# Two-layer transformer trunk with gated feed-forward, windowed attention and pooling

A Trainium2 kernel in raw Bass, and a series of changes to it. Each change is traced through the code, then its result is given.

The kernel runs two layers over 256 tokens, held as two tiles of 128 rows in `resid`; each layer is a gated feed-forward stage, a mixing stage and a second feed-forward stage. SP loads weight units into the three slots of `w_raw`; ScalarE rounds each unit into `w_hi` and VectorE writes the remainder into `w_lo`, so that PE can form float32 products from high and low parts. PE transposes `resid` into PSUM, projects it, and sums the down and output products in `ps` banks 2 to 5, which VectorE adds back to `resid`. GpSimd computes the reciprocal norms and gathers the attention bias through a DRAM scratch. Every engine runs its own program, and explicit semaphores with running counts order the slots, PSUM banks and SBUF buffers between them.

## The inputs

The reference program's inputs, by name, type and shape:

~~~text
x: float32 [1, 256, 1024]
ffn1_norm: float32 [2, 1024]
ffn1_w_gate: float32 [2, 1024, 2816]
ffn1_w_up: float32 [2, 1024, 2816]
ffn1_w_down: float32 [2, 2816, 1024]
mix_norm: float32 [2, 1024]
w_in: float32 [2, 1024, 2048]
rpb: float32 [2, 8, 15, 31]
w_pool: float32 [2, 4, 128, 128]
pool_scale: float32 [2, 512]
w_out: float32 [2, 1024, 1024]
ffn2_norm: float32 [2, 1024]
ffn2_w_gate: float32 [2, 1024, 2816]
ffn2_w_up: float32 [2, 1024, 2816]
ffn2_w_down: float32 [2, 2816, 1024]
final_norm: float32 [1024]
~~~

## The kernel

This version passes the check below. Parts that the changes do not touch are left out, as marked.

~~~python
from contextlib import ExitStack
import concourse.bass as bass
from concourse import mybir
D_MODEL = 1024
SEQ = 256
DEPTH = 2
GRID_W = 64
N_HEADS = 8
HEAD_DIM = 64
WIN_ROWS = 8
WIN_COLS = 16
D_ATTN = N_HEADS * HEAD_DIM
POOL_WINDOWS = (2, 4, 8, 16)
N_GROUPS = len(POOL_WINDOWS)
POOL_FROM = 128 - max(POOL_WINDOWS) // 2
D_FF = 2816
RMS_EPS = 1e-6
P = 128
TT = SEQ // P
KT = D_MODEL // P
ROWS = SEQ // GRID_W
FC = 256
N_FF_CHUNKS = D_FF // FC
LAST = N_FF_CHUNKS - 1
UNIT = 2048
HALF = UNIT // 2
HALF_TILE = 64
BANK = 512
SLOTS = 3
DELTAS = ROWS + 2
STAGES = 3
WARM_UP = 8
GATHER_FROM = 2
PAGE_PAD = 480
FF1 = dict(g=(0, 1), d=2, stage=0)
FF2 = dict(g=(2, 0), d=1, stage=2)
MIX_SLOTS = [1, 2, 0, 2, 0, 1, 2, 0, 1, 2, 0, 1]
MIX_LOADS = [0, 1, 2, 5, 3, 4, 6, 7, 8, 9, 10, 11]
# ... lines 39 to 51 left out
BEFORE, PER_LAYER = unit_counts()
# ... lines 53 to 55 left out
def trunk(nc, x, ffn1_norm, ffn1_w_gate, ffn1_w_up, ffn1_w_down, mix_norm, w_in, rpb, w_pool,
# ... lines 57 to 60 left out
    ACT = mybir.ActivationFunctionType
    ALU = mybir.AluOpType
    ctx = ExitStack()
    with ctx:
        def sb(name, shape, dt=F32):
            return ctx.enter_context(nc.sbuf_tensor(name, shape, dt))
        def sem(name):
            return ctx.enter_context(nc.semaphore(name))
# ... lines 69 to 108 left out
        inv_sum = sb("inv_sum", [P, N_HEADS, TT])
        bias_dram = nc.dram_tensor("bias_scratch", [DEPTH, P, N_HEADS * DELTAS * GRID_W], F32,
                                   kind="Internal").ap()
        ps = ctx.enter_context(nc.psum_tensor("ps", [P, 8, BANK], F32))
        def acc(t, dh):
            return ps[:, 2 + 2 * t + dh, :]
        def xt_bank(t, h):
            return 6 if h == 0 else 2 + 2 * t
        def xt_halves(t, h):
            return ps[:, xt_bank(t, h):xt_bank(t, h) + 2, 0:4 * HALF_TILE].rearrange(
                "p b (k c) -> p k b c", c=HALF_TILE)
        def diff_t(g):
            return z[:, g // 2, 1, (g % 2) * SEQ:(g % 2 + 1) * SEQ]
        raw_ready = [sem(f"raw_ready{s}") for s in range(SLOTS)]
        hi_ready = [sem(f"hi_ready{s}") for s in range(SLOTS)]
        lo_ready = [sem(f"lo_ready{s}") for s in range(SLOTS)]
        g0_used = sem("g0_used")
# ... lines 126 to 184 left out
        def raw_count(slot, n):
            return 32 * n + 32 if slot == FF1["d"] else 32 * n
        def unit_no(layer, stage, slot, k):
            return layer * PER_LAYER[slot] + (BEFORE[stage][slot] + k)
        def mix_number(layer, j):
            return unit_no(layer, 1, MIX_SLOTS[j], MIX_SLOTS[:j].count(MIX_SLOTS[j]))
        def chunk_no(layer, ff, i):
            return layer * (2 * N_FF_CHUNKS) + ((ff["stage"] // 2) * N_FF_CHUNKS + i)
        def first_unit(layer, ff, a):
            return ff["g"][a], unit_no(layer, ff["stage"], ff["g"][a], 0)
        def gt_no(layer, ff, i):
            return layer * (2 * (N_FF_CHUNKS + 1)) + ((ff["stage"] // 2) * (N_FF_CHUNKS + 1) + i)
        def down_no(layer, ff, i):
            return layer * (2 * LAST) + ((ff["stage"] // 2) * LAST + i)
        block = ctx.enter_context(nc.Block())
        @block.sync
        def _(sp):
            def wait_raw_free(slot, n):
                sp.wait_ge(lo_ready[slot], 4 * n + 1)
# ... lines 204 to 211 left out
            def load_down(layer, ff, weights, i, slot, k):
                wait_raw_free(slot, unit_no(layer, ff["stage"], slot, k))
                dst = w_raw[slot][:, :].rearrange("p (k c) -> p k c", k=2)
                for kt in range(2):
                    src = weights[2][bass.ds(layer, 1), bass.ds(i * FC + kt * P, P), :]
                    sp.dma_start(dst[:, kt, :], src.rearrange("o p c -> p (o c)")
                                 ).then_inc(raw_ready[slot], 16)
            def load_first(layer, ff, weights):
                def quarter(a, k0, k1, q):
                    slot = ff["g"][a]
                    dst = w_raw[slot][:, :].rearrange("p (k m c) -> p k m c", k=4, m=2)
                    for m, w in enumerate(weights[:2]):
                        src = w[layer, a * 512 + k0 * P:a * 512 + k1 * P, 0:FC]
                        sp.dma_start(dst[:, k0:k1, m, :], src.rearrange("(k p) c -> p k c", p=P)
                                     ).then_inc(first_raw[q], 16)
                sp.dma_start(resid[:, 0, 0:512], x[0, 0:P, 0:512]).then_inc(x_half_loaded, 16)
                quarter(0, 0, 1, 0)
                sp.dma_start(resid[:, 0, 512:], x[0, 0:P, 512:]).then_inc(x_loaded[0], 16)
                for k in range(1, 4):
                    quarter(0, k, k + 1, k)
                sp.dma_start(resid[:, 1, :], x[0, P:2 * P, :]).then_inc(x_loaded[1], 16)
                quarter(1, 0, 2, 4)
                quarter(1, 2, 4, 5)
# ... lines 235 to 239 left out
                with sp.Fori(2, N_FF_CHUNKS) as i:
                    load_gate_up(layer, ff, weights, i, 0)
                    load_gate_up(layer, ff, weights, i, 1)
                    load_down(layer, ff, weights, i - 1, ff["d"], i - 1)
                load_down(layer, ff, weights, LAST, ff["g"][0], N_FF_CHUNKS)
            def load_mix(layer):
                for j in MIX_LOADS:
                    slot = MIX_SLOTS[j]
                    wait_raw_free(slot, mix_number(layer, j))
                    if j < 8:
                        c, a = (0, 1, 3, 2)[j // 2], j % 2
                        dst = w_raw[slot][:, :].rearrange("p (k c) -> p k c", k=4)
                        src = w_in[bass.ds(layer, 1), a * 512:(a + 1) * 512, c * 512:(c + 1) * 512]
                        src = src.rearrange("o (k p) c -> p (o k) c", p=P)
                        step = 2
                    else:
                        kt = (4, 6, 0, 2)[j - 8]
                        dst = w_raw[slot][:, :].rearrange("p (k c) -> p k c", k=2)
                        src = w_out[bass.ds(layer, 1), kt * P:(kt + 2) * P, :]
                        src = src.rearrange("o (k p) c -> p (o k) c", p=P)
                        step = 1
                    for h in (1, 0):
                        sp.dma_start(dst[:, h * step:(h + 1) * step, :],
                                     src[:, h * step:(h + 1) * step, :]
                                     ).then_inc(raw_ready[slot], 16)
# ... lines 265 to 277 left out
        def _(pool):
# ... lines 279 to 282 left out
            def rstd_of(number):
                for t in range(TT):
                    pool.wait_ge(sq_ready[t], number + 1)
                    nc.gpsimd.tensor_tensor(mean_eps[:, t:t + 1], mean_sq[:, t:t + 1],
                                            eps[:, :], ALU.add).then_inc(mean_ready, 1)
                    pool.wait_ge(mean_ready, number * TT + (t + 1))
                    nc.gpsimd.tensor_tensor(rstd[:, t, :], mean_eps[:, t:t + 1],
                                            minus_half[:, :], ALU.pow).then_inc(rstd_ready[t], 1)
                    pool.wait_ge(rstd_ready[t], number + 1)
                    nc.gpsimd.tensor_tensor(rstd_scaled[:, t, :],
                                            rstd[:, t, :].to_broadcast([P, 2]),
                                            rstd_factors[:, :], ALU.mult
                                            ).then_inc(scaled_ready[t], 1)
            rpb_row = 2 * WIN_COLS - 1
            rpb_head = (2 * WIN_ROWS - 1) * rpb_row
            scratch = bias_dram.rearrange("l p (h e) -> l p h e", h=N_HEADS)
            def gather_rows(layer, ff, number):
                for i in range(N_HEADS):
                    pool.wait_ge(g0_used, chunk_no(layer, ff, i + GATHER_FROM) + 1)
                    for rq in range(P // GRID_W):
                        first = ((number * N_HEADS + i) * rpb_head
                                 + (WIN_ROWS - 3 - rq) * rpb_row + WIN_COLS - 1)
                        src = bass.AP(rpb.tensor, first,
                                      [[rpb_row, DELTAS], [-1, GRID_W], [1, GRID_W]])
                        pool.dma_start(
                            scratch[number, rq * GRID_W:(rq + 1) * GRID_W, i, :]
                            .rearrange("p (d c) -> d p c", d=DELTAS), src
                        ).then_inc(bias_rows_loaded, 16)
            def load_bias(layer, after):
                pool.wait_ge(g0_used, chunk_no(layer, FF1, after) + 1)
                pool.wait_ge(bias_rows_loaded, 16 * 2 * N_HEADS * (layer + 1))
                pool.dma_start(bias[:, :, :, :].rearrange("p h d c -> p (h d c)"),
                               bias_dram[layer, :, :]).then_inc(bias_loaded, 16)
            pool.wait_ge(eps_ready, 1)
            rstd_of(0)
            gather_rows(0, FF1, 0)
            load_bias(0, N_HEADS + GATHER_FROM)
            rstd_of(1)
            rstd_of(2)
            gather_rows(0, FF2, 1)
            rstd_of(3)
            load_bias(1, 5)
            rstd_of(4)
            rstd_of(5)
            last = STAGES * DEPTH
            pool.wait_ge(sq_ready[0], last + 1)
            nc.gpsimd.tensor_tensor(mean_eps[:, 0:1], mean_sq[:, 0:1], eps[:, :], ALU.add
                                    ).then_inc(mean_ready, 1)
            pool.wait_ge(mean_ready, last * TT + 1)
            nc.gpsimd.tensor_tensor(rstd[:, 0, :], mean_eps[:, 0:1], minus_half[:, :], ALU.pow
                                    ).then_inc(rstd_ready[0], 1)
            pool.wait_ge(tail_mean_ready, 1)
            nc.gpsimd.tensor_tensor(rstd[:, 1, :], mean_eps[:, 1:2], minus_half[:, :], ALU.pow
                                    ).then_inc(rstd_ready[1], 1)
        @block.scalar
        def _(act):
# ... lines 339 to 342 left out
            load_gain(0)
            act.dma_start(ident[:, :], identity).then_inc(ident_loaded, 16)
            for j in (1, 2):
                load_gain(j)
# ... lines 347 to 355 left out
            def load_tables():
# ... lines 357 to 359 left out
                act.dma_start(final_gain[:, :],
                              final_norm.rearrange("(o n) -> o n", o=1).to_broadcast([P, D_MODEL])
                              ).then_inc(tables_loaded, 16)
            def split_hi(slot, n, used=None, gains_of=None, halves=(0, 1)):
                if 0 in halves:
                    act.wait_ge(raw_ready[slot], raw_count(slot, n))
                    if used:
                        act.wait_ge(*used)
                for h in halves:
                    if gains_of is None:
                        part = slice(h * HALF, (h + 1) * HALF)
                        nc.scalar.activation(w_hi[slot][:, part], w_raw[slot][:, part], ACT.Copy
                                             ).then_inc(hi_ready[slot], 2)
                        continue
                    for k in range(2 * h, 2 * h + 2):
                        part = slice(k * BANK, (k + 1) * BANK)
                        stage, layer, first = gains_of
                        g = gains[:, stage, layer, first + k:first + k + 1]
                        nc.scalar.activation(w_hi[slot][:, part], w_raw[slot][:, part], ACT.Copy,
                                             scale=g).then_inc(hi_ready[slot], 1)
            def squares(number, t):
                if number == 0:
                    act.wait_ge(x_loaded[t], 16)
                    if t == 0:
                        act.wait_ge(x_half_loaded, 16)
                else:
                    act.wait_ge(resid_ready[t], 2 * number)
                nc.scalar.activation(normed[:, t, :], resid[:, t, :], ACT.Square,
                                     scale=D_MODEL ** -0.5, accum_out=mean_sq[:, t:t + 1]).then_inc(sq_ready[t], 1)
            def store_xt_hi(number, t, h):
                act.wait_ge(xt_ready, number * 4 + (2 * t + h + 1))
                nc.scalar.activation(
                    xt_hi[:, t, 4 * h:4 * h + 4, :].rearrange("p k (b c) -> p k b c", b=2),
                    xt_halves(t, h), ACT.Copy).then_inc(xt_hi_ready, 1)
            def norm(layer, stage, late, late_used):
                number = layer * STAGES + stage
                for h in range(2):
                    store_xt_hi(number, 0, h)
                split_hi(*late, used=late_used, gains_of=(stage, layer, 4))
                squares(number, 0)
                for h in range(2):
                    store_xt_hi(number, 1, h)
                squares(number, 1)
            def first_hi(q, a, k):
                slot = FF1["g"][a]
# ... lines 405 to 409 left out
            def first_norm():
                store_xt_hi(0, 0, 0)
                act.wait_ge(gains_stored, 1)
                for k in range(2):
                    first_hi(k, 0, k)
                store_xt_hi(0, 0, 1)
                for k in range(2, 4):
                    first_hi(k, 0, k)
                for h in range(2):
                    store_xt_hi(0, 1, h)
                squares(0, 0)
                for k in range(4):
                    first_hi(4 + k // 2, 1, k)
                squares(0, 1)
                act.wait_ge(gains_stored, 2)
            def store_gt_hi(layer, ff, i):
                act.wait_ge(gt_ready, gt_no(layer, ff, i) + 1)
                nc.scalar.activation(gt_hi[:, 0, :, :, :], ps[:, 6, :], ACT.Copy
                                     ).then_inc(gt_hi_ready, 1)
            def store_last_gt_hi(layer, ff, t):
                act.wait_ge(gt_ready, gt_no(layer, ff, LAST + t) + 1)
                nc.scalar.activation(gt_hi[:, 1, :, t, :],
                                     ps[:, t, 0:FC].rearrange("p (k q) -> p k q", k=2),
                                     ACT.Copy).then_inc(gt_hi_ready, 1)
            def silu_of(layer, ff, i, t):
                act.wait_ge(gu_ready[t], chunk_no(layer, ff, i) + 1)
                nc.scalar.activation(silu[:, t, :], ps[:, t, 0:FC], ACT.Silu, scale=rstd[:, t, :]
                                     ).then_inc(silu_ready[t], 1)
# ... lines 438 to 447 left out
            def ff_stage(layer, ff, following=None):
                for t in range(TT):
                    act.wait_ge(scaled_ready[t], layer * STAGES + (ff["stage"] + 1))
                silu_of(layer, ff, 0, 0)
                unit_g0(layer, ff, 1)
                silu_of(layer, ff, 0, 1)
                unit_g1(layer, ff, 1)
                with act.Fori(1, LAST) as i:
                    unit_down(layer, ff, i - 1)
                    store_gt_hi(layer, ff, i - 1)
                    silu_of(layer, ff, i, 0)
                    unit_g0(layer, ff, i + 1)
                    silu_of(layer, ff, i, 1)
                    unit_g1(layer, ff, i + 1)
                if ff is FF1:
                    load_params(layer)
                    if layer == 0:
                        load_tables()
                unit_down(layer, ff, LAST - 1)
                store_gt_hi(layer, ff, LAST - 1)
                silu_of(layer, ff, LAST, 0)
                unit_g0(layer, ff, N_FF_CHUNKS, gained=False)
                silu_of(layer, ff, LAST, 1)
                store_last_gt_hi(layer, ff, 0)
                if following:
                    following()
                store_last_gt_hi(layer, ff, 1)
            def mix_unit(layer, j):
                b = mix_before(j)
                if b is None:
                    used = None
                elif b >= 8:
                    used = (w_out_used, layer * 3 + (b - 7))
                elif b % 2 == 0:
                    used = (z_used, layer * 4 + (b // 2 + 1))
                else:
                    used = (z_ready, layer * 8 + (b + 1))
                split_hi(MIX_SLOTS[j], mix_number(layer, j), used,
                         gains_of=(1, layer, 4 * (j % 2)) if j < 8 else None)
            def store_qp(layer, c, t):
                act.wait_ge(z_ready, layer * 8 + (2 * c + t + 1))
                nc.scalar.activation(z[:, t, c, :], ps[:, t, :], ACT.Copy,
                                     scale=rstd_scaled[:, t, 1:2] if c == 0 else rstd[:, t, :]
                                     ).then_inc(z_qp_stored, 1)
            def exps(layer, h):
                act.wait_ge(max_ready, layer * N_HEADS + (h + 1))
                for t in range(TT):
                    done = nc.scalar.activation(
# ... lines 496 to 498 left out
            def store_probs_t(layer, h):
                act.wait_ge(probs_t_ready, layer * N_HEADS + (h + 1))
                nc.scalar.activation(scores[:, h, :, :].rearrange("p t c -> p (t c)"),
                                     ps[:, 6 + h % 2, :], ACT.Copy).then_inc(probs_t_stored, 1)
            def mix_stage(layer):
                mix_unit(layer, 2)
                for t in range(TT):
                    act.wait_ge(scaled_ready[t], layer * STAGES + 2)
                store_qp(layer, 0, 0)
                store_qp(layer, 0, 1)
                mix_unit(layer, 3)
                mix_unit(layer, 5)
                for h in range(2):
                    act.wait_ge(qk_t_ready, layer * 4 + (h + 1))
                    nc.scalar.activation(q_t[:, 2 * h:2 * h + 2, :, :], ps[:, 6 + h, :], ACT.Copy
                                         ).then_inc(q_t_stored, 1)
                mix_unit(layer, 4)
                mix_unit(layer, 6)
                store_qp(layer, 2, 0)
                exps(layer, 0)
                exps(layer, 1)
                mix_unit(layer, 7)
                exps(layer, 2)
# ... lines 522 to 537 left out
                for g in range(N_GROUPS):
                    act.wait_ge(pooled_ready, layer * 2 + (g // 2 + 1))
                    nc.scalar.activation(
                        xt_hi[:, :, 4 + g, :],
                        ps[:, 4 + g // 2, (g % 2) * SEQ:(g % 2 + 1) * SEQ]
                        .rearrange("p (t q) -> p t q", t=TT),
                        ACT.Copy, scale=pool_scale_sb[:, g:g + 1]).then_inc(pooled_hi_ready, 1)
                mix_unit(layer, 10)
                for b in range(2):
# ... lines 547 to 567 left out
            for h in range(2):
                part = slice(h * BANK, (h + 1) * BANK)
                act.wait_ge(resid_ready[1], 2 * (STAGES * DEPTH - 1) + h + 1)
                nc.scalar.activation(z[:, 1, h, :], resid[:, 1, part], ACT.Square,
                                     scale=D_MODEL ** -0.5, accum_out=half_sq[:, h:h + 1]
                                     ).then_inc(half_sq_ready[h], 1)
            act.wait_ge(rstd_ready[1], STAGES * DEPTH + 1)
            act.wait_ge(gained_ready, 1)
            nc.scalar.activation(normed[:, 1, 0:BANK], z[:, 1, 2, :], ACT.Copy, scale=rstd[:, 1, :]
                                 ).then_inc(out_ready[1][0], 1)
        @block.vector
        def _(dve):
            nc.vector.memset(zeros[:, :].bitcast(F32), 0.0).then_inc(zeros_ready, 1)
            for slot in range(SLOTS):
                nc.vector.memset(seeds[:, slot:slot + 1], 0.0).then_inc(lo_ready[slot], 1)
            def split_lo(slot, n, gains_of=None, halves=(0, 1)):
                for h in halves:
                    if gains_of is None:
                        part = slice(h * HALF, (h + 1) * HALF)
                        dve.wait_ge(hi_ready[slot], 4 * n + (2 * h + 2))
                        nc.vector.tensor_tensor(w_lo[slot][:, part], w_raw[slot][:, part],
                                                w_hi[slot][:, part].bitcast(F32), ALU.subtract
                                                ).then_inc(lo_ready[slot], 2)
                        continue
                    for k in range(2 * h, 2 * h + 2):
                        part = slice(k * BANK, (k + 1) * BANK)
                        dve.wait_ge(hi_ready[slot], 4 * n + (k + 1))
                        stage, layer, first = gains_of
                        g = gains[:, stage, layer, first + k:first + k + 1]
                        nc.vector.scalar_tensor_tensor(
                            w_lo[slot][:, part], w_raw[slot][:, part], g,
                            w_hi[slot][:, part].bitcast(F32), ALU.mult, ALU.subtract
                        ).then_inc(lo_ready[slot], 1)
            def add_to_residual(number, t, h):
                part = slice(h * BANK, (h + 1) * BANK)
                dve.wait_ge(acc_ready[t], 2 * (number - 1) + h + 1)
                nc.vector.tensor_tensor(resid[:, t, part], acc(t, h), resid[:, t, part],
                                        ALU.add).then_inc(resid_ready[t], 1)
            def store_xt_lo(number, t, h):
                dve.wait_ge(xt_hi_ready, number * 4 + (2 * t + h + 1))
                nc.vector.tensor_tensor(
                    xt_lo[:, t, 4 * h:4 * h + 4, :].rearrange("p k (b c) -> p k b c", b=2),
                    xt_halves(t, h),
                    xt_hi[:, t, 4 * h:4 * h + 4, :].bitcast(F32)
                    .rearrange("p k (b c) -> p k b c", b=2), ALU.subtract
                ).then_inc(xt_lo_ready, 1)
            def norm(layer, stage, late, early=None):
                number = layer * STAGES + stage
                for h in range(2):
                    add_to_residual(number, 0, h)
                if early:
                    split_lo(*early, gains_of=(stage, layer, 0))
                for h in range(2):
                    store_xt_lo(number, 0, h)
                for h in range(2):
                    add_to_residual(number, 1, h)
                split_lo(*late, gains_of=(stage, layer, 4))
                for h in range(2):
                    store_xt_lo(number, 1, h)
            def store_gains(n, first, last):
                dve.wait_ge(gains_t_ready, n)
                nc.vector.tensor_copy(
                    gains[:, first:last, :, :].rearrange("p j l k -> p (j l k)"),
                    ps[:, 1, first * DEPTH * KT:last * DEPTH * KT]).then_inc(gains_stored, 1)
            def first_norm():
                slots = FF1["g"]
                store_xt_lo(0, 0, 0)
                split_lo(slots[0], 0, gains_of=(0, 0, 0), halves=(0,))
                store_xt_lo(0, 0, 1)
                store_gains(2, 1, STAGES)
                split_lo(slots[0], 0, gains_of=(0, 0, 0), halves=(1,))
                for h in range(2):
                    store_xt_lo(0, 1, h)
                split_lo(slots[1], 0, gains_of=(0, 0, 4))
            def gate(layer, ff, i, t):
                dve.wait_ge(silu_ready[t], chunk_no(layer, ff, i) + 1)
                nc.vector.scalar_tensor_tensor(gated[:, t, :], ps[:, t, FC:2 * FC],
                                               rstd_scaled[:, t, 0:1], silu[:, t, :], ALU.mult, ALU.mult
                                               ).then_inc(gated_ready[t], 1)
            def store_gt_lo(layer, ff, i):
                dve.wait_ge(gt_hi_ready, gt_no(layer, ff, i) + 1)
                nc.vector.tensor_tensor(
                    gt_lo[:, 0, :, :, :].rearrange("p k t q -> p (k t q)"), ps[:, 6, :],
                    gt_hi[:, 0, :, :, :].rearrange("p k t q -> p (k t q)").bitcast(F32),
                    ALU.subtract).then_inc(gt_lo_ready, 1)
            def store_last_gt_lo(layer, ff, t):
                dve.wait_ge(gt_hi_ready, gt_no(layer, ff, LAST + t) + 1)
                nc.vector.tensor_tensor(
                    gt_lo[:, 1, :, t, :], ps[:, t, 0:FC].rearrange("p (k q) -> p k q", k=2),
                    gt_hi[:, 1, :, t, :].bitcast(F32), ALU.subtract).then_inc(gt_lo_ready, 1)
            def unit(layer, ff, slot, k, gains_from=None):
                split_lo(slot, unit_no(layer, ff["stage"], slot, k),
                         gains_of=None if gains_from is None else (ff["stage"], layer, gains_from))
            def ff_stage(layer, ff, following=None):
                g0, g1 = ff["g"]
                for t in range(TT):
                    dve.wait_ge(scaled_ready[t], layer * STAGES + (ff["stage"] + 1))
                gate(layer, ff, 0, 0)
                unit(layer, ff, g0, 1, gains_from=0)
                gate(layer, ff, 0, 1)
                unit(layer, ff, g1, 1, gains_from=4)
                with dve.Fori(1, LAST) as i:
                    unit(layer, ff, ff["d"], i - 1)
                    store_gt_lo(layer, ff, i - 1)
                    gate(layer, ff, i, 0)
                    unit(layer, ff, g0, i + 1, gains_from=0)
                    gate(layer, ff, i, 1)
                    unit(layer, ff, g1, i + 1, gains_from=4)
                unit(layer, ff, ff["d"], LAST - 1)
                store_gt_lo(layer, ff, LAST - 1)
                gate(layer, ff, LAST, 0)
                unit(layer, ff, g0, N_FF_CHUNKS)
                gate(layer, ff, LAST, 1)
                store_last_gt_lo(layer, ff, 0)
                if following:
                    following()
                store_last_gt_lo(layer, ff, 1)
            def mix_unit(layer, j, halves=(0, 1)):
                split_lo(MIX_SLOTS[j], mix_number(layer, j),
                         gains_of=(1, layer, 4 * (j % 2)) if j < 8 else None, halves=halves)
# ... lines 688 to 691 left out
            def add_bias(layer, h):
                dve.wait_ge(scores_ready, layer * N_HEADS + (h + 1))
                nc.vector.memset(wait_mark[:, :], 0.0)
                for t in range(TT):
                    done = nc.vector.tensor_tensor_reduce(
# ... lines 697 to 700 left out
                done.then_inc(biased_ready, 1)
                dve.wait_ge(biased_ready, layer * N_HEADS + (h + 1))
                nc.vector.tensor_scalar(neg_max[:, h, :], row_max[:, h, :], -1.0, None, ALU.mult
                                        ).then_inc(max_ready, 1)
# ... lines 705 to 715 left out
            def mix_stage(layer):
# ... lines 717 to 725 left out
                for t in range(TT):
                    dve.wait_ge(scaled_ready[t], layer * STAGES + 2)
                mix_unit(layer, 5)
                store_kv(layer, 1, 0)
# ... lines 730 to 762 left out
                for g in range(N_GROUPS):
                    if g % 2 == 0:
                        dve.wait_ge(pooled_hi_ready, layer * N_GROUPS + (g + 2))
                    nc.vector.scalar_tensor_tensor(
# ... lines 767 to 769 left out
                        pool_scale_sb[:, g:g + 1], xt_hi[:, :, 4 + g, :].bitcast(F32),
                        ALU.mult, ALU.subtract).then_inc(pooled_lo_ready, 1)
                mix_unit(layer, 10)
                for b in range(2):
                    dve.wait_ge(heads_t_hi_ready, layer * 2 + (b + 1))
                    nc.vector.tensor_tensor(
                        xt_lo[:, :, 2 * b:2 * b + 2, :],
                        ps[:, b, :].rearrange("p (g t q) -> p t g q", g=2, t=TT),
                        xt_hi[:, :, 2 * b:2 * b + 2, :].bitcast(F32), ALU.subtract
                    ).then_inc(heads_t_lo_ready, 1)
                mix_unit(layer, 11)
                unit(layer, FF2, FF2["g"][0], 0, gains_from=0)
            store_gains(1, 0, 1)
            dve.wait_ge(gains_stored, 1)
            for layer in range(DEPTH):
                if layer == 0:
                    first_norm()
                    dve.wait_ge(gains_stored, 2)
                else:
                    norm(layer, 0, first_unit(layer, FF1, 1), early=first_unit(layer, FF1, 0))
                ff_stage(layer, FF1, following=lambda: mix_unit(layer, 0))
                dve.wait_ge(params_loaded, layer * 32 + 32)
                norm(layer, 1, (MIX_SLOTS[1], mix_number(layer, 1)))
                dve.wait_ge(tables_loaded, 48)
# ... lines 794 to 821 left out
        def _(pe):
# ... lines 823 to 834 left out
            def wait_split(slot, n, quarters):
                pe.wait_ge(lo_ready[slot], 4 * n + (quarters + 1))
            def project_in(bank, t, slots, numbers, used, before={}, after={}):
                for kt in range(KT):
                    a, k = kt // 4, kt % 4
# ... lines 840 to 848 left out
                    if t == TT - 1 and kt == 3:
                        last.then_inc(used, 1)
                    if kt in after:
                        after[kt]()
                return last
            def project_first(bank, slots, numbers, number):
                for a in range(2):
                    slot = slots[a]
                    pe.wait_ge(xt_hi_ready, number * 4 + (a + 1))
                    for k in range(4):
                        wait_split(slot, numbers[a], k + 1)
                        cols = slice(k * BANK, (k + 1) * BANK)
                        hi_products(ps[:, bank, :], xt_hi[:, 0, 4 * a + k, :],
                                    w_hi[slot][:, cols], w_lo[slot][:, cols], a + k == 0)
                    pe.wait_ge(xt_lo_ready, number * 4 + (a + 1))
                    for k in range(4):
                        if (a, k) == (1, 0):
                            transpose_resid(number, 1)
                        last = nc.tensor.matmul(ps[:, bank, :], xt_lo[:, 0, 4 * a + k, :],
                                                w_hi[slot][:, k * BANK:(k + 1) * BANK],
                                                start=False, stop=(a, k) == (1, 3))
                return last
# ... lines 871 to 877 left out
            def transpose_resid(number, t):
                for h in range(2):
                    if number == 0:
                        pe.wait_ge(*((x_half_loaded, 16) if (t, h) == (0, 0) else (x_loaded[t], 16)))
                    else:
                        pe.wait_ge(resid_ready[t], number * 2 + (h - 1))
                    if t == 1:
                        pe.wait_ge(xt_lo_ready, number * 4 + (h + 1))
                    for k in range(4):
                        c = (4 * h + k) * P
                        for b in range(2):
                            rows = slice(b * HALF_TILE, (b + 1) * HALF_TILE)
                            to = slice(k * HALF_TILE, (k + 1) * HALF_TILE)
                            last = nc.tensor.transpose(ps[:, xt_bank(t, h) + b, to],
                                                       resid[rows, t, c:c + P], ident[rows, rows])
                    last.then_inc(xt_ready, 1)
            def gate_up(layer, ff, i, t, before={}):
                numbers = [unit_no(layer, ff["stage"], s, i) for s in ff["g"]]
                return project_in(t, t, ff["g"], numbers, g0_used, before)
            def transpose_gated(layer, ff, i):
                for t in range(TT):
                    pe.wait_ge(gated_ready[t], chunk_no(layer, ff, i) + 1)
                    for k in range(2):
                        last = nc.tensor.transpose(ps[:, 6, (k * TT + t) * P:(k * TT + t + 1) * P],
                                                   gated[:, t, k * P:(k + 1) * P], ident[:, :])
                last.then_inc(gt_ready, 1)
            def transpose_last_gated(layer, ff, t):
                pe.wait_ge(gated_ready[t], chunk_no(layer, ff, LAST) + 1)
                for k in range(2):
                    last = nc.tensor.transpose(ps[:, t, k * P:(k + 1) * P],
                                               gated[:, t, k * P:(k + 1) * P], ident[:, :])
                last.then_inc(gt_ready, 1)
            def down(layer, ff, i, t, k, slot, number, wait, start=False, stop=False, parts=(0, 1)):
                buf = 1 if isinstance(i, int) and i >= LAST else 0
                if wait:
                    pe.wait_ge(gt_lo_ready, gt_no(layer, ff, i) + 1)
                return into_acc(t, slot, number, k, gt_hi[:, buf, k, t, :], gt_lo[:, buf, k, t, :],
                                wait, start, stop, parts)
            def first_gate_up():
                for a in range(2):
                    slot = FF1["g"][a]
                    for t in range(TT):
                        if a == 0 and t == 1:
                            transpose_resid(0, 1)
                            pe.wait_ge(gains_stored, 2)
                        for k in range(4):
                            wait_split(slot, 0, k + 1)
                            if k == 0:
                                pe.wait_ge(xt_lo_ready, 2 * t + a + 1)
                            cols = slice(k * BANK, (k + 1) * BANK)
                            last = split_products(
                                [ps[:, t, :]], xt_hi[:, t, 4 * a + k, :], xt_lo[:, t, 4 * a + k, :],
                                [w_hi[slot][:, cols]], [w_lo[slot][:, cols]],
                                (a, k) == (0, 0), (a, k) == (1, 3))
                        if (a, t) == (0, 1):
                            last.then_inc(g0_used, 1)
                        if a == 1:
                            last.then_inc(gu_ready[t], 1)
            def chunk(layer, ff, i, first):
                d = ff["d"]
                for t in range(TT):
                    pe.wait_ge(gated_ready[t], chunk_no(layer, ff, i))
                    gate_up(layer, ff, i, t).then_inc(gu_ready[t], 1)
                    if t == 0:
# ... lines 942 to 946 left out
                last.then_inc(down_used, 1)
            def ff_stage(layer, ff, final=False):
                d = ff["d"]
                number = layer * STAGES + ff["stage"]
                if number == 0:
                    first_gate_up()
                else:
                    project_first(0, ff["g"], [first_unit(layer, ff, a)[1] for a in range(2)], number
                                  ).then_inc(gu_ready[0], 1)
                    gate_up(layer, ff, 0, 1,
                            {0: lambda: pe.wait_ge(xt_lo_ready, number * 4 + 3),
                             4: lambda: pe.wait_ge(xt_lo_ready, number * 4 + 4)}
                            ).then_inc(gu_ready[1], 1)
                chunk(layer, ff, 1, True)
                with pe.Fori(2, LAST) as i:
                    chunk(layer, ff, i, False)
                for t in range(TT):
                    pe.wait_ge(gated_ready[t], chunk_no(layer, ff, LAST))
                    gate_up(layer, ff, LAST, t).then_inc(gu_ready[t], 1)
                    if t == 0:
                        transpose_gated(layer, ff, LAST - 1)
                n = unit_no(layer, ff["stage"], d, LAST - 1)
                m = unit_no(layer, ff["stage"], ff["g"][0], N_FF_CHUNKS)
                for t in range(TT):
                    transpose_last_gated(layer, ff, t)
                    for parts in (((0,), (1,)) if final and t == 1 else ((0, 1),)):
                        for k in range(2):
                            last = down(layer, ff, LAST - 1, t, k, d, n, t == 0, parts=parts)
                        if t == 1 and 1 in parts:
                            last.then_inc(down_used, 1)
                        if t == 1 and not final:
                            transpose_resid(number + 1, 0)
                        for k in range(2):
                            down(layer, ff, LAST + t, t, k, ff["g"][0], m, k == 0 or t == 0,
                                 stop=acc_ready[t] if k == 1 else False, parts=parts)
            def project_z(layer, c, t, before={}, after={}):
                slots = MIX_SLOTS[2 * c:2 * c + 2]
                numbers = [mix_number(layer, 2 * c + a) for a in range(2)]
                project_in(t + 2 * (c % 2), t, slots, numbers, z_used, before, after
                           ).then_inc(z_ready, 1)
# ... lines 987 to 994 left out
            def pair_scores(layer, pair):
                if pair >= 1:
                    pe.wait_ge(biased_ready, layer * N_HEADS + 2 * pair)
                for t in range(TT):
                    for e in range(2):
# ... lines 1000 to 1005 left out
            def wait_probs_t_stored(layer, h):
                pe.wait_ge(probs_t_stored, layer * N_HEADS + (h + 1))
            def transpose_probs(layer, h):
                pe.wait_ge(normalised_ready, layer * N_HEADS + (h + 1))
                if h >= 2:
                    wait_probs_t_stored(layer, h - 2)
# ... lines 1012 to 1029 left out
            def pool_differences(layer, j):
                if j == 0:
                    pe.wait_ge(z_qp_stored, layer * 4 + 4)
                pe.wait_ge(biased_ready, layer * N_HEADS + (N_HEADS - 1 + j))
                for g in (2 * j, 2 * j + 1):
                    for k in range(TT):
# ... lines 1036 to 1048 left out
            def out_tile(layer, t, j, k, wait, start=False, stop=False):
                kt = (4, 6, 0, 2)[j - 8] + k
                return into_acc(t, MIX_SLOTS[j], mix_number(layer, j), k, xt_hi[:, t, kt, :],
                                xt_lo[:, t, kt, :], wait, start, stop)
            def mix_stage(layer):
                number = layer * STAGES + 1
                project_first(0, MIX_SLOTS[0:2], [mix_number(layer, a) for a in range(2)], number
                              ).then_inc(z_ready, 1)
                project_z(layer, 0, 1, {0: lambda: pe.wait_ge(xt_lo_ready, number * 4 + 3),
                                        4: lambda: pe.wait_ge(xt_lo_ready, number * 4 + 4)})
                project_z(layer, 1, 0)
                pe.wait_ge(z_qp_stored, layer * 4 + 2)
                for h in range(2):
# ... lines 1062 to 1072 left out
                def t(h):
                    transpose_probs(layer, h)
# ... lines 1075 to 1106 left out
                        if j == 10 and t == 1:
                            last.then_inc(w_out_used, 1)
                            transpose_resid(number + 1, 0)
            def transpose_gains(j):
                pe.wait_ge(gains_loaded[j], 16)
                rows = DEPTH * KT
                return nc.tensor.transpose(ps[:, 1, j * rows:(j + 1) * rows], gain_rows[j][:, :],
                                           ident[0:rows, 0:rows])
            pe.wait_ge(zeros_ready, 1)
            for n in range(WARM_UP):
                last = nc.tensor.matmul(ps[:, n % 2, :], zeros[:, 0:P], zeros[:, :],
                                        start=True, stop=True)
            last.then_inc(down_used, 1)
            pe.wait_ge(ident_loaded, 16)
            transpose_gains(0).then_inc(gains_t_ready, 1)
            transpose_resid(0, 0)
            pe.wait_ge(gains_stored, 1)
            transpose_gains(1)
            transpose_gains(2).then_inc(gains_t_ready, 1)
            for layer in range(DEPTH):
                ff_stage(layer, FF1)
                mix_stage(layer)
                ff_stage(layer, FF2, final=layer == DEPTH - 1)
_INS = ["x", "ffn1_norm", "ffn1_w_gate", "ffn1_w_up", "ffn1_w_down", "mix_norm", "w_in", "rpb",
        "w_pool", "pool_scale", "w_out", "ffn2_norm", "ffn2_w_gate", "ffn2_w_up", "ffn2_w_down",
        "final_norm"]
def _constants():
# ... lines 1134 to 1139 left out
    col_mask = np.tile(col_mask, (P // GRID_W, 1))
# ... lines 1141 to 1147 left out
def kernel(**inputs):
# ... lines 1149 to 1155 left out
    for name, a in named.items():
        arrays[f"in_{name}_dram"] = a
        args.append(nc.dram_tensor(f"in_{name}_dram", a.shape, mybir.dt.from_np(a.dtype),
                                   kind="ExternalInput").ap())
    args.append(nc.dram_tensor("out_0_dram", (1, SEQ, D_MODEL), mybir.dt.float32,
# ... lines 1161 to 1165 left out
~~~

## The check

Each version is built for the chip and then run in the instruction-level simulator with its race detector on. The run must end, and the outputs must be finite and agree with the reference within bounds. A version can fail by a data race (a PSUM bank conflict among them), a semaphore race, a deadlock, NaN or inf, wrong values, a read of memory that it has not written, or a refusal by the build. The simulator fills memory that was never written with NaN and refuses most reads of bytes that still belong to an earlier tile.

## Change 1, to the kernel above

~~~diff
--- before.py
+++ after.py
@@ -784,7 +784,6 @@
             for layer in range(DEPTH):
                 if layer == 0:
                     first_norm()
-                    dve.wait_ge(gains_stored, 2)
                 else:
                     norm(layer, 0, first_unit(layer, FF1, 1), early=first_unit(layer, FF1, 0))
                 ff_stage(layer, FF1, following=lambda: mix_unit(layer, 0))
~~~

The change removes the Vector engine's own wait for `gains_stored` to reach 2 after `first_norm`. Two things are to be checked: whether every later `split_lo` that reads `gains` for stages 1 and 2 is ordered after the copy in `store_gains(2, 1, STAGES)`, and whether PE writes `ps` bank 1 in `first_gate_up` only after that copy has read it.

The copy in `store_gains(2, 1, STAGES)` fills `gains` for stages 1 and 2 and raises `gains_stored` from 1 to 2. The Trainium skill's page "VectorE: DVE Perf Modes" says that a same-engine read after a write still needs a semaphore. PE passes `pe.wait_ge(gains_stored, 2)` at `a == 0 and t == 1`, and only afterwards raises `gu_ready[0]` with the products of `a == 1`. `silu_of` waits for that count and raises `silu_ready[0]`, and VectorE's `gate(layer, ff, 0, 0)` waits for it in turn. Every `split_lo` for stage 1 or 2 lies behind that gate, so it is ordered after the copy.

In bank 1, `transpose_gains(1)` and `transpose_gains(2)` fill columns 16 to 47, which the copy reads. In `first_gate_up` the products of `t == 0` go to bank 0, and `transpose_resid(0, 1)` writes banks 6, 7, 4 and 5. The first product there into bank 1 belongs to `t == 1`. PE's own wait for 2 stands ahead of it and is kept, so the copy has read the bank by then.

Verdict: it passes the check.

Result: the version passed the check.

## Change 2, to the kernel above

~~~diff
--- before.py
+++ after.py
@@ -24,7 +24,6 @@
 LAST = N_FF_CHUNKS - 1
 UNIT = 2048
 HALF = UNIT // 2
-HALF_TILE = 64
 BANK = 512
 SLOTS = 3
 DELTAS = ROWS + 2
@@ -112,11 +111,6 @@
         ps = ctx.enter_context(nc.psum_tensor("ps", [P, 8, BANK], F32))
         def acc(t, dh):
             return ps[:, 2 + 2 * t + dh, :]
-        def xt_bank(t, h):
-            return 6 if h == 0 else 2 + 2 * t
-        def xt_halves(t, h):
-            return ps[:, xt_bank(t, h):xt_bank(t, h) + 2, 0:4 * HALF_TILE].rearrange(
-                "p b (k c) -> p k b c", c=HALF_TILE)
         def diff_t(g):
             return z[:, g // 2, 1, (g % 2) * SEQ:(g % 2 + 1) * SEQ]
         raw_ready = [sem(f"raw_ready{s}") for s in range(SLOTS)]
@@ -388,9 +382,8 @@
                                      scale=D_MODEL ** -0.5, accum_out=mean_sq[:, t:t + 1]).then_inc(sq_ready[t], 1)
             def store_xt_hi(number, t, h):
                 act.wait_ge(xt_ready, number * 4 + (2 * t + h + 1))
-                nc.scalar.activation(
-                    xt_hi[:, t, 4 * h:4 * h + 4, :].rearrange("p k (b c) -> p k b c", b=2),
-                    xt_halves(t, h), ACT.Copy).then_inc(xt_hi_ready, 1)
+                nc.scalar.activation(xt_hi[:, t, 4 * h:4 * h + 4, :], ps[:, 6 + h, :],
+                                     ACT.Copy).then_inc(xt_hi_ready, 1)
             def norm(layer, stage, late, late_used):
                 number = layer * STAGES + stage
                 for h in range(2):
@@ -606,10 +599,9 @@
             def store_xt_lo(number, t, h):
                 dve.wait_ge(xt_hi_ready, number * 4 + (2 * t + h + 1))
                 nc.vector.tensor_tensor(
-                    xt_lo[:, t, 4 * h:4 * h + 4, :].rearrange("p k (b c) -> p k b c", b=2),
-                    xt_halves(t, h),
-                    xt_hi[:, t, 4 * h:4 * h + 4, :].bitcast(F32)
-                    .rearrange("p k (b c) -> p k b c", b=2), ALU.subtract
+                    xt_lo[:, t, 4 * h:4 * h + 4, :],
+                    ps[:, 6 + h, :].rearrange("p (k q) -> p k q", k=4),
+                    xt_hi[:, t, 4 * h:4 * h + 4, :].bitcast(F32), ALU.subtract
                 ).then_inc(xt_lo_ready, 1)
             def norm(layer, stage, late, early=None):
                 number = layer * STAGES + stage
@@ -624,17 +616,11 @@
                 split_lo(*late, gains_of=(stage, layer, 4))
                 for h in range(2):
                     store_xt_lo(number, 1, h)
-            def store_gains(n, first, last):
-                dve.wait_ge(gains_t_ready, n)
-                nc.vector.tensor_copy(
-                    gains[:, first:last, :, :].rearrange("p j l k -> p (j l k)"),
-                    ps[:, 1, first * DEPTH * KT:last * DEPTH * KT]).then_inc(gains_stored, 1)
             def first_norm():
                 slots = FF1["g"]
                 store_xt_lo(0, 0, 0)
                 split_lo(slots[0], 0, gains_of=(0, 0, 0), halves=(0,))
                 store_xt_lo(0, 0, 1)
-                store_gains(2, 1, STAGES)
                 split_lo(slots[0], 0, gains_of=(0, 0, 0), halves=(1,))
                 for h in range(2):
                     store_xt_lo(0, 1, h)
@@ -779,11 +765,17 @@
                     ).then_inc(heads_t_lo_ready, 1)
                 mix_unit(layer, 11)
                 unit(layer, FF2, FF2["g"][0], 0, gains_from=0)
+            def store_gains(n, first, last):
+                dve.wait_ge(gains_t_ready, n)
+                nc.vector.tensor_copy(
+                    gains[:, first:last, :, :].rearrange("p j l k -> p (j l k)"),
+                    ps[:, 4 - n, first * DEPTH * KT:last * DEPTH * KT]).then_inc(gains_stored, 1)
             store_gains(1, 0, 1)
             dve.wait_ge(gains_stored, 1)
             for layer in range(DEPTH):
                 if layer == 0:
                     first_norm()
+                    store_gains(2, 1, STAGES)
                     dve.wait_ge(gains_stored, 2)
                 else:
                     norm(layer, 0, first_unit(layer, FF1, 1), early=first_unit(layer, FF1, 0))
@@ -885,11 +877,8 @@
                         pe.wait_ge(xt_lo_ready, number * 4 + (h + 1))
                     for k in range(4):
                         c = (4 * h + k) * P
-                        for b in range(2):
-                            rows = slice(b * HALF_TILE, (b + 1) * HALF_TILE)
-                            to = slice(k * HALF_TILE, (k + 1) * HALF_TILE)
-                            last = nc.tensor.transpose(ps[:, xt_bank(t, h) + b, to],
-                                                       resid[rows, t, c:c + P], ident[rows, rows])
+                        last = nc.tensor.transpose(ps[:, 6 + h, k * P:(k + 1) * P],
+                                                   resid[:, t, c:c + P], ident[:, :])
                     last.then_inc(xt_ready, 1)
             def gate_up(layer, ff, i, t, before={}):
                 numbers = [unit_no(layer, ff["stage"], s, i) for s in ff["g"]]
@@ -919,7 +908,6 @@
                     for t in range(TT):
                         if a == 0 and t == 1:
                             transpose_resid(0, 1)
-                            pe.wait_ge(gains_stored, 2)
                         for k in range(4):
                             wait_split(slot, 0, k + 1)
                             if k == 0:
@@ -950,6 +938,7 @@
                 number = layer * STAGES + ff["stage"]
                 if number == 0:
                     first_gate_up()
+                    pe.wait_ge(gains_stored, 2)
                 else:
                     project_first(0, ff["g"], [first_unit(layer, ff, a)[1] for a in range(2)], number
                                   ).then_inc(gu_ready[0], 1)
@@ -1110,7 +1099,7 @@
             def transpose_gains(j):
                 pe.wait_ge(gains_loaded[j], 16)
                 rows = DEPTH * KT
-                return nc.tensor.transpose(ps[:, 1, j * rows:(j + 1) * rows], gain_rows[j][:, :],
+                return nc.tensor.transpose(ps[:, 3 if j == 0 else 2, j * rows:(j + 1) * rows], gain_rows[j][:, :],
                                            ident[0:rows, 0:rows])
             pe.wait_ge(zeros_ready, 1)
             for n in range(WARM_UP):
@@ -1120,7 +1109,6 @@
             pe.wait_ge(ident_loaded, 16)
             transpose_gains(0).then_inc(gains_t_ready, 1)
             transpose_resid(0, 0)
-            pe.wait_ge(gains_stored, 1)
             transpose_gains(1)
             transpose_gains(2).then_inc(gains_t_ready, 1)
             for layer in range(DEPTH):
~~~

The change transposes `resid` in whole 128-row tiles into `ps` banks 6 and 7, moves the gain transposes to banks 3 and 2, and stores the later gains after `first_norm`. Two things are to be checked: whether earlier readers of banks 6 and 7 have finished when `transpose_resid` writes them, and whether `store_gains` has read banks 3 and 2 before `into_acc` writes them.

`transpose_resid` now writes bank 6 for `h == 0` and bank 7 for `h == 1`. For `t == 1` it waits for `xt_lo_ready` at `number * 4 + (h + 1)`, raised by `store_xt_lo(number, 0, h)`, which itself waits for ScalarE's `xt_hi_ready`; both readers of tile 0 are done. At the end of `ff_stage`, tile 1's readers were awaited at `number * 4 + 4` before chunk 0 ended, and bank 6's `store_gt_lo` is awaited by `gt_lo_ready` in `down` for `LAST - 1`. At the end of `mix_stage` the call stands where `h == 0` already wrote both banks behind the same waits, so no reader is newly exposed.

`transpose_gains` writes bank 3 for `j == 0` and bank 2 otherwise; `4 - n` reads 3, then 2. `acc` covers banks 2 to 5, while `first_gate_up` puts its products in banks 0 and 1. PE then waits for `gains_stored` at 2, which takes both copies, before `chunk(layer, ff, 1, True)`. That count needs `gains_t_ready` at 2, raised before the layer loop, so the wait is met.

Verdict: it passes the check.

Result: the version passed the check.

## Change 3, on top of change 1

~~~diff
--- before.py
+++ after.py
@@ -949,7 +949,9 @@
                 number = layer * STAGES + ff["stage"]
                 if number == 0:
                     first_gate_up()
+                    pe.wait_ge(gains_stored, 2)
                 else:
+                    transpose_resid(number, 0)
                     project_first(0, ff["g"], [first_unit(layer, ff, a)[1] for a in range(2)], number
                                   ).then_inc(gu_ready[0], 1)
                     gate_up(layer, ff, 0, 1,
@@ -973,8 +975,6 @@
                             last = down(layer, ff, LAST - 1, t, k, d, n, t == 0, parts=parts)
                         if t == 1 and 1 in parts:
                             last.then_inc(down_used, 1)
-                        if t == 1 and not final:
-                            transpose_resid(number + 1, 0)
                         for k in range(2):
                             down(layer, ff, LAST + t, t, k, ff["g"][0], m, k == 0 or t == 0,
                                  stop=acc_ready[t] if k == 1 else False, parts=parts)
@@ -1051,6 +1051,7 @@
                                 xt_lo[:, t, kt, :], wait, start, stop)
             def mix_stage(layer):
                 number = layer * STAGES + 1
+                transpose_resid(number, 0)
                 project_first(0, MIX_SLOTS[0:2], [mix_number(layer, a) for a in range(2)], number
                               ).then_inc(z_ready, 1)
                 project_z(layer, 0, 1, {0: lambda: pe.wait_ge(xt_lo_ready, number * 4 + 3),
~~~

The change moves `transpose_resid` for tile 0 from the end of `ff_stage` to the start of `mix_stage` and of each later `ff_stage`, and adds a PE wait on `gains_stored`. Two things are to be checked: whether each norm's increments of `xt_ready` match the counts in `store_xt_hi`, and whether the banks `transpose_resid` writes have no pending reader at the new points.

Numbers 0 and 1 each raise `xt_ready` by four, to 8. Under `if j == 10 and t == 1:` in `mix_stage`, `transpose_resid(number + 1, 0)` is still there, while `ff_stage` now also opens with `transpose_resid(number, 0)`. For FF2 of layer 0, number 2, tile 0 is therefore transposed twice: the first call brings the count to 10, the second to 12. `store_xt_hi(2, 1, 0)` expects 11 to mean tile 1, so the counts no longer match.

The banks fail before that. `store_xt_hi(2, 0, 0)` waits for 9, which the first call supplies, and reads banks 6 and 7. The second call writes banks 6 and 7 again at `h == 0`. It waits only for `resid_ready[0]` at 3, already met by the first call; its `xt_lo_ready` wait stands under `if t == 1:`. PE's write and ScalarE's read of bank 6 thus have no order between them.

The wrong counts for tile 1 come later in ScalarE's program. The added `gains_stored` wait is harmless, since PE already passed the same count inside `first_gate_up`.

Verdict: it fails with a data race.

Result: the version failed with a data race.

~~~text
PsumBankConflict: PSUM bank conflict (core 0): Activation READ(ps) and the earlier PE WRITE(ps) both use PSUM bank 6, partitions 0-31, and nothing orders them: the earlier instruction is PE instruction #1312 and engine Activation is only synchronized with PE instructions through #1287. Two engines may not access one 2048-byte PSUM bank within the same 32-partition quadrant at the same time, reads included and whether or not their bytes overlap (here partitions 0-127 on PE and 0-127 on Activation): the bank is one single-ported RAM per partition and the hardware does not arbitrate. On trn2 the NEFF runs to completion and NRT reports TRAINIUM_NC_ERROR_TYPE_PSUM_COLLISION (NRT_EXEC_COMPLETED_WITH_ERR, code 1004), a colliding read can return corrupted data and a colliding Activation or DVE write is mostly dropped; measured for every pairing of a PE write, an Activation read or write and a DVE read or write in one block, clean across quadrants and across banks. Order the two with a semaphore wait, or put them on different banks. (neuron-cc's scheduler fences such pairs, in a pass concourse does not run; Tile serializes the accesses to each PSUM bank.)
[cut]
~~~

## Change 4, on top of change 2

~~~diff
--- before.py
+++ after.py
@@ -505,6 +505,7 @@
                     act.wait_ge(qk_t_ready, layer * 4 + (h + 1))
                     nc.scalar.activation(q_t[:, 2 * h:2 * h + 2, :, :], ps[:, 6 + h, :], ACT.Copy
                                          ).then_inc(q_t_stored, 1)
+                mix_unit(layer, 5)
                 mix_unit(layer, 4)
                 mix_unit(layer, 6)
                 store_qp(layer, 2, 0)
@@ -609,11 +610,12 @@
                     add_to_residual(number, 0, h)
                 if early:
                     split_lo(*early, gains_of=(stage, layer, 0))
+                split_lo(*late, gains_of=(stage, layer, 4), halves=(0,))
                 for h in range(2):
                     store_xt_lo(number, 0, h)
+                split_lo(*late, gains_of=(stage, layer, 4), halves=(1,))
                 for h in range(2):
                     add_to_residual(number, 1, h)
-                split_lo(*late, gains_of=(stage, layer, 4))
                 for h in range(2):
                     store_xt_lo(number, 1, h)
             def first_norm():
~~~

The change adds a `mix_unit(layer, 5)` call on ScalarE after the `q_t` copies and splits VectorE's late `split_lo` in `norm` into two halves around `store_xt_lo`. Two things are to be checked: whether `hi_ready` and the writes of `w_hi` agree with the unit numbers that `split_lo` assumes, and whether the reordered waits in `norm` can all be met.

ScalarE already runs `mix_unit(layer, 5)` after `mix_unit(layer, 3)`. FF1 puts eleven units in slot 1 and mix unit 0 follows, so in layer 0 unit 5 is number 12. `split_lo` waits for `hi_ready[1]` at 49 to 52, which the first call supplies, and reads `w_hi[1]` quarter by quarter.

The added call writes those quarters again. Its waits, `raw_ready[1]` and `used`, carry the first call's values and are already met; `split_hi` never waits for `lo_ready`, which VectorE raises after reading. The `q_t` copies between wait for PE, but the printed wait ahead of that PE work is `pe.wait_ge(z_qp_stored, layer * 4 + 2)`, a count that ScalarE raises in `store_qp`. `project_z` takes unit 4 ahead of unit 5 and ScalarE splits unit 4 only after the added line, so PE's use of unit 5 cannot carry that order either. The write of `w_hi[1]` races with VectorE's read from the first quarter on. The call also lifts `hi_ready[1]` to 56, so the later unit 13 would start its low split too early.

In `norm` the moved halves need `split_hi(*late, ...)`. The `store_xt_hi` calls ahead of it depend on transposes that need `resid_ready[0]`, raised by `add_to_residual` calls still in front, so `store_xt_lo` closes no circle.

Verdict: it fails with a data race.

Result: the version failed with a data race.

~~~text
RaceCondition: Single-core race (core 0)
WRITE(w_hi1) without proper synchronization with prior op READ(w_hi1) which is DVE instruction #183, but this WRITE is only synchronized with DVE instructions through #178.
Prior Instruction I-1492 : DVE TensorScalarPtr wait:S[hi_ready1]>=49 out=[dt.float32r@w_lo1_set:[[2048, 128], [1, 512]]] in=[dt.float32@w_raw1_set:[[2048, 128], [1, 512]], dt.float32@gains_set+20:[[48, 128], [1, 1]], dt.float32@w_hi1_set:[[2048, 128], [1, 512]]] op0=AluOpType.mult reverse0=False op1=AluOpType.subtract reverse1=False apply_transpose=False is_tensor_scalar_addr=False is_scalar_tensor_tensor=True is_tensor_tensor_scan=False negate_second_output=False  update:S[lo_ready1]++1
[cut]
~~~

## Change 5, on top of change 2

~~~diff
--- before.py
+++ after.py
@@ -24,6 +24,7 @@
 LAST = N_FF_CHUNKS - 1
 UNIT = 2048
 HALF = UNIT // 2
+HALF_TILE = 64
 BANK = 512
 SLOTS = 3
 DELTAS = ROWS + 2
@@ -111,6 +112,8 @@
         ps = ctx.enter_context(nc.psum_tensor("ps", [P, 8, BANK], F32))
         def acc(t, dh):
             return ps[:, 2 + 2 * t + dh, :]
+        def halves_of(cols):
+            return ps[:, 6:8, cols].rearrange("p b (k c) -> p k b c", c=HALF_TILE)
         def diff_t(g):
             return z[:, g // 2, 1, (g % 2) * SEQ:(g % 2 + 1) * SEQ]
         raw_ready = [sem(f"raw_ready{s}") for s in range(SLOTS)]
@@ -382,8 +385,9 @@
                                      scale=D_MODEL ** -0.5, accum_out=mean_sq[:, t:t + 1]).then_inc(sq_ready[t], 1)
             def store_xt_hi(number, t, h):
                 act.wait_ge(xt_ready, number * 4 + (2 * t + h + 1))
-                nc.scalar.activation(xt_hi[:, t, 4 * h:4 * h + 4, :], ps[:, 6 + h, :],
-                                     ACT.Copy).then_inc(xt_hi_ready, 1)
+                nc.scalar.activation(
+                    xt_hi[:, t, 4 * h:4 * h + 4, :].rearrange("p k (b c) -> p k b c", b=2),
+                    halves_of(slice(h * 256, (h + 1) * 256)), ACT.Copy).then_inc(xt_hi_ready, 1)
             def norm(layer, stage, late, late_used):
                 number = layer * STAGES + stage
                 for h in range(2):
@@ -599,9 +603,10 @@
             def store_xt_lo(number, t, h):
                 dve.wait_ge(xt_hi_ready, number * 4 + (2 * t + h + 1))
                 nc.vector.tensor_tensor(
-                    xt_lo[:, t, 4 * h:4 * h + 4, :],
-                    ps[:, 6 + h, :].rearrange("p (k q) -> p k q", k=4),
-                    xt_hi[:, t, 4 * h:4 * h + 4, :].bitcast(F32), ALU.subtract
+                    xt_lo[:, t, 4 * h:4 * h + 4, :].rearrange("p k (b c) -> p k b c", b=2),
+                    halves_of(slice(h * 256, (h + 1) * 256)),
+                    xt_hi[:, t, 4 * h:4 * h + 4, :].bitcast(F32)
+                    .rearrange("p k (b c) -> p k b c", b=2), ALU.subtract
                 ).then_inc(xt_lo_ready, 1)
             def norm(layer, stage, late, early=None):
                 number = layer * STAGES + stage
@@ -877,8 +882,11 @@
                         pe.wait_ge(xt_lo_ready, number * 4 + (h + 1))
                     for k in range(4):
                         c = (4 * h + k) * P
-                        last = nc.tensor.transpose(ps[:, 6 + h, k * P:(k + 1) * P],
-                                                   resid[:, t, c:c + P], ident[:, :])
+                        for b in range(2):
+                            rows = slice(b * HALF_TILE, (b + 1) * HALF_TILE)
+                            to = (4 * h + k) * HALF_TILE
+                            last = nc.tensor.transpose(ps[:, 6 + b, to:to + HALF_TILE],
+                                                       resid[rows, t, c:c + P], ident[rows, rows])
                     last.then_inc(xt_ready, 1)
             def gate_up(layer, ff, i, t, before={}):
                 numbers = [unit_no(layer, ff["stage"], s, i) for s in ff["g"]]
~~~

The change transposes `resid` in 64-row halves, so that each `h` fills 256 columns of both `ps` banks 6 and 7. Two things are to be checked: whether PE's writes for one `h` are kept apart from ScalarE's and VectorE's reads of the other in the same banks, and whether `halves_of` reads the columns in the order in which `transpose_resid` writes them.

For each `h`, `transpose_resid` issues eight transposes, alternating `b` between banks 6 and 7, and the last raises `xt_ready` by one. With `to = (4 * h + k) * HALF_TILE`, `h == 0` fills columns 0 to 255 of both banks and `h == 1` columns 256 to 511. At number 0, tile 0, `store_xt_hi(0, 0, 0)` waits for `xt_ready` at 1 and reads banks 6 and 7. PE goes straight on to `h == 1`, waiting only for `x_loaded[0]`; the `xt_lo_ready` wait applies under `if t == 1:`. PE therefore writes banks 6 and 7 while ScalarE may be reading them. The Trainium skill's page "PSUM — Partial Sum Buffer" says that two engines in one bank and quadrant collide even at disjoint columns, so separate column ranges do not help. Bank 6 is unordered between the two engines.

The column order is right: `halves_of` regroups to `p k b c`, so tile `4 * h + k` takes 64 columns from bank 6 and then 64 from bank 7, as the transposes placed them. The failure is the sharing of the banks.

Verdict: it fails with a data race.

Result: the version failed with a data race.

~~~text
PsumBankConflict: PSUM bank conflict (core 0): Activation READ(ps) and the earlier PE WRITE(ps) both use PSUM bank 6, partitions 0-31, and nothing orders them: the earlier instruction is PE instruction #24 and engine Activation is only synchronized with PE instructions through #17. Two engines may not access one 2048-byte PSUM bank within the same 32-partition quadrant at the same time, reads included and whether or not their bytes overlap (here partitions 0-127 on PE and 0-127 on Activation): the bank is one single-ported RAM per partition and the hardware does not arbitrate. On trn2 the NEFF runs to completion and NRT reports TRAINIUM_NC_ERROR_TYPE_PSUM_COLLISION (NRT_EXEC_COMPLETED_WITH_ERR, code 1004), a colliding read can return corrupted data and a colliding Activation or DVE write is mostly dropped; measured for every pairing of a PE write, an Activation read or write and a DVE read or write in one block, clean across quadrants and across banks. Order the two with a semaphore wait, or put them on different banks. (neuron-cc's scheduler fences such pairs, in a pass concourse does not run; Tile serializes the accesses to each PSUM bank.)
[cut]
~~~

## Change 6, to the kernel above

~~~diff
--- before.py
+++ after.py
@@ -919,7 +919,6 @@
                     for t in range(TT):
                         if a == 0 and t == 1:
                             transpose_resid(0, 1)
-                            pe.wait_ge(gains_stored, 2)
                         for k in range(4):
                             wait_split(slot, 0, k + 1)
                             if k == 0:
~~~

The change removes PE's wait for `gains_stored` to reach 2 before the second token tile in `first_gate_up`. Two things are to be checked: whether the remaining waits, such as that on `xt_lo_ready`, order the products into `ps` bank 1 after the read in `store_gains(2, 1, STAGES)`, and whether later readers of `gains` still wait for that copy.

At `t == 1`, `a == 0`, PE still waits for `xt_lo_ready` at `2 * t + a + 1`, which is 3, before its first product into bank 1. That count comes from `store_xt_lo(0, 1, 0)`. In VectorE's `first_norm` this call stands behind `store_gains(2, 1, STAGES)` and behind the `split_lo` with `halves=(1,)`. The Trainium skill's page "PSUM — Partial Sum Buffer" states that VectorE's queue is strict FIFO, so the copy has read bank 1 by the time the later instruction signals. The products of `t == 0` go to bank 0, and `transpose_resid(0, 1)` writes banks 6, 7, 4 and 5, so nothing in `first_gate_up` touches bank 1 earlier.

Readers of `gains` are ScalarE and VectorE, not PE. Inside `first_norm` they read stage 0, which `store_gains(1, 0, 1)` copied and which `act.wait_ge(gains_stored, 1)` and `dve.wait_ge(gains_stored, 1)` cover. For stages 1 and 2, ScalarE's `first_norm` ends with `act.wait_ge(gains_stored, 2)`, and VectorE keeps `dve.wait_ge(gains_stored, 2)` after its own. Both waits remain in place.

Verdict: it passes the check.

Result: the version passed the check.

## Change 7, to the kernel above

~~~diff
--- before.py
+++ after.py
@@ -634,7 +634,6 @@
                 store_xt_lo(0, 0, 0)
                 split_lo(slots[0], 0, gains_of=(0, 0, 0), halves=(0,))
                 store_xt_lo(0, 0, 1)
-                store_gains(2, 1, STAGES)
                 split_lo(slots[0], 0, gains_of=(0, 0, 0), halves=(1,))
                 for h in range(2):
                     store_xt_lo(0, 1, h)
@@ -779,6 +778,11 @@
                     ).then_inc(heads_t_lo_ready, 1)
                 mix_unit(layer, 11)
                 unit(layer, FF2, FF2["g"][0], 0, gains_from=0)
+            def store_gains(n, first, last):
+                dve.wait_ge(gains_t_ready, n)
+                nc.vector.tensor_copy(
+                    gains[:, first:last, :, :].rearrange("p j l k -> p (j l k)"),
+                    ps[:, 4 - n, first * DEPTH * KT:last * DEPTH * KT]).then_inc(gains_stored, 1)
             store_gains(1, 0, 1)
             dve.wait_ge(gains_stored, 1)
             for layer in range(DEPTH):
~~~

The change drops the `store_gains(2, 1, STAGES)` call from `first_norm` and adds a second definition of `store_gains` that reads `ps` bank `4 - n`. Two things are to be checked: whether the bank that `store_gains` reads is the one that `transpose_gains` writes, and whether `gains_stored` reaches every count that PE, ScalarE and VectorE wait for.

`transpose_gains` writes `ps[:, 1, j * rows:(j + 1) * rows]`, with `rows` equal to 16, so all gains lie in bank 1. The second definition of `store_gains` replaces the first before `store_gains(1, 0, 1)` runs, and with `n` equal to 1 it reads bank `4 - n`, which is bank 3, columns 0 to 15.

PE's warm-up products use banks 0 and 1. Bank 3 is first written by `transpose_resid(0, 0)` at `h == 1`, where `xt_bank(0, 1)` is 2 and `b == 1` adds one. That stands behind the increment of `gains_t_ready`, behind the eight transposes of `h == 0` and behind a wait on `x_loaded[0]`. VectorE waits only for `gains_t_ready` at 1, so its copy is not held for that write and reads bytes of `ps` never written.

The counts hold a second fault. With the call in `first_norm` gone, `gains_stored` stops at 1, while PE, ScalarE and VectorE each wait for 2. Those waits lie in or after `first_gate_up` and `first_norm`, and the copy from bank 3 comes before VectorE's layer loop, so the unwritten read is met first.

Verdict: it reads memory that it has not written, or goes out of bounds.

Result: the version read memory that it had not written, or went out of bounds.

~~~text
RuntimeError: Attempt to read data for psum tensor ps (id: 1) accessed memory that's uninitialized
~~~
